# A change to a kernel

A Trainium2 kernel in Tile for eight cores. Each change is traced through the code before it is run; then its result is given, and at the end why.

## The inputs

From the reference program:

~~~python
D_MODEL = 1024
BATCH = 1
SEQ = 128
DEPTH = 1
DEC_BATCH = 1
DEC_SEQ = 512
PAST_LEN = 128
GRID_W = 64
N_HEADS = 8
HEAD_DIM = 64
D_NA = N_HEADS * HEAD_DIM
D_POOL = 512
POOL_WINDOWS = (2, 4, 8, 16)
N_POOL_GROUPS = len(POOL_WINDOWS)
POOL_GROUP = D_POOL // N_POOL_GROUPS
WIN_H = 8
WIN_W = 16
QB_W = 16
KB_W = 2 * QB_W
NQB = GRID_W // QB_W
D_FF = 2816
CONV_W = 3
Q_BLOCK = 128
EPS = 1e-6
NEG_INF = -1e30
D_IN = D_POOL + 3 * D_NA + 2 * D_MODEL
IN_SPLITS = (D_POOL, D_POOL + D_NA, D_POOL + 2 * D_NA, D_POOL + 3 * D_NA, D_POOL + 3 * D_NA + D_MODEL)
kernel_name = "hybrid_pool_natten_dit_step"
_drawn_inputs = setup_float32
def setup_float32(seed: int = 0) -> dict:
    key = jax.random.key(0)
    ks = jax.random.split(key, 24)
    def nrm(k, shape, scale):
        return jax.random.normal(k, shape, jnp.float32) * scale
    return {
        "x_prompt": nrm(ks[0], (BATCH, SEQ, D_MODEL), 1.0),
        "x_sample": nrm(ks[1], (DEC_BATCH, DEC_SEQ, D_MODEL), 1.0),
        "cache_k": nrm(ks[2], (DEC_BATCH, DEPTH, N_HEADS, PAST_LEN, HEAD_DIM), 1.0),
        "cache_v": nrm(ks[3], (DEC_BATCH, DEPTH, N_HEADS, PAST_LEN, HEAD_DIM), 1.0),
        "c": nrm(ks[4], (DEC_BATCH, D_MODEL), 1.0),
        "c_ctx": nrm(ks[5], (D_MODEL,), 1.0),
        "norm_mix_g": 1.0 + nrm(ks[6], (DEPTH, D_MODEL), 0.1),
        "norm_ffn_g": 1.0 + nrm(ks[7], (DEPTH, D_MODEL), 0.1),
        "w_mod": nrm(ks[8], (DEPTH, D_MODEL, 6 * D_MODEL), 0.5 * D_MODEL ** -0.5),
        "b_mod": nrm(ks[9], (DEPTH, 6 * D_MODEL), 0.02),
        "w_in": nrm(ks[10], (DEPTH, D_MODEL, D_IN), D_MODEL ** -0.5),
        "q_norm_g": 1.0 + nrm(ks[11], (DEPTH, HEAD_DIM), 0.1),
        "k_norm_g": 1.0 + nrm(ks[12], (DEPTH, HEAD_DIM), 0.1),
        "pool_w": nrm(ks[13], (DEPTH, N_POOL_GROUPS, POOL_GROUP, POOL_GROUP), POOL_GROUP ** -0.5),
        "pool_scale": 1.0 + nrm(ks[14], (DEPTH, D_POOL), 0.1),
        "na_rpb": nrm(ks[15], (DEPTH, N_HEADS, 2 * WIN_H - 1, 2 * WIN_W - 1), 0.1),
        "w_pool_proj": nrm(ks[16], (DEPTH, D_POOL, D_MODEL), D_POOL ** -0.5),
        "w_na_proj": nrm(ks[17], (DEPTH, D_NA, D_MODEL), D_NA ** -0.5),
        "w_o": nrm(ks[18], (DEPTH, D_MODEL, D_MODEL), D_MODEL ** -0.5),
        "w_up": nrm(ks[19], (DEPTH, D_MODEL, 2 * D_FF), D_MODEL ** -0.5),
        "ffn_conv_w": nrm(ks[20], (DEPTH, CONV_W, 2 * D_FF), CONV_W ** -0.5),
        "ffn_conv_b": nrm(ks[21], (DEPTH, 2 * D_FF), 0.02),
        "w_down": nrm(ks[22], (DEPTH, D_FF, D_MODEL), D_FF ** -0.5),
    }
def setup_float32(seed=0):
    import zlib
    import numpy as np
    out = dict(_drawn_inputs(seed))
    spreads = {}
    factors = {'cache_k': 6.131,
     'cache_v': 4.911,
     'q_norm_g': 8.0,
     'pool_scale': 3.989,
     'na_rpb': 8.0,
     'ffn_conv_b': 8.0}
    for name, (base, spread) in spreads.items():
        noise = np.random.default_rng([zlib.crc32(name.encode()), seed]).standard_normal(out[name].shape)
        drawn = base * np.exp(spread * noise) if base else spread * noise
        out[name] = jnp.asarray(drawn.astype(out[name].dtype))
    for name, factor in factors.items():
        out[name] = (out[name] * factor).astype(out[name].dtype)
    return out
def setup_inputs():
    return {k: jnp.asarray(v).astype(jnp.bfloat16) for k, v in setup_float32(0).items()}
~~~

## The kernel

This version passes the check below.

~~~python
import ml_dtypes
import numpy as np
from concourse import mybir
import concourse.bass as bass
N_CORES = 8
ALL = ("core_a", "core_b", "hbm")
F32 = mybir.dt.float32
BF = mybir.dt.bfloat16
AF = mybir.ActivationFunctionType
OP = mybir.AluOpType
AX = mybir.AxisListType
EPS = 1e-6
BAND = (0, 8, 24, 32)
EOFF = (16, 8, 8, 0)
POOLW = (2, 4, 8, 16)
BCH = (0, 1, 3, 4)
PTOT = 3 * 256 + 128
FW = (128, 128, 96)
def input_shard_spec():
    return {
        "x_prompt": (None, ALL, None),
        "x_sample": (None, ALL, None),
        "cache_k": (None, None, ALL, None, None),
        "cache_v": (None, None, ALL, None, None),
        "na_rpb": (None, ALL, None, None),
    }
def _pool_mat(L, w):
    t = np.arange(L)
    lo = np.clip(t - w // 2, 0, L)
    hi = np.clip(t + w - w // 2, 0, L)
    s = np.arange(L)[:, None]
    a = ((s >= lo[None]) & (s < hi[None])).astype(np.float32) / (hi - lo)[None].astype(np.float32)
    return a - np.eye(L, dtype=np.float32)
def _perm():
    ch, r, c = np.meshgrid(np.arange(8), np.arange(8), np.arange(8), indexing="ij")
    return (r * 64 + ch * 8 + c).reshape(-1)
def _row_perm():
    m = np.zeros((128, 128), np.float32)
    for r in range(8):
        for q in range(2):
            for c in range(8):
                m[127 - (r * 16 + q * 8 + c), q * 64 + r * 8 + c] = 1.0
    return m
def _pool_table():
    out = np.zeros((N_CORES, 128, PTOT), np.float32)
    for r in range(N_CORES):
        w = POOLW[r // 2]
        a = _pool_mat(512, w)
        perm = _perm()
        a = a[perm][:, perm]
        for n, i in enumerate((0, 1, 3)):
            for b in range(4):
                ch = (2 * i - 1 + b) % 8
                out[r, :, 256 * n + 64 * b:256 * n + 64 * b + 64] = a[128 * i:128 * i + 128, 64 * ch:64 * ch + 64]
        out[r, :, 768:896] = _pool_mat(128, w)
    return out.astype(ml_dtypes.bfloat16)
def _parity():
    out = np.zeros((N_CORES, 128, 1), np.float32)
    for r in range(N_CORES):
        out[r, 64 * (r % 2):64 * (r % 2) + 64] = 1.0
    return out
def _consts():
    out = np.zeros((128, 384), np.float32)
    out[:, 0:128] = np.eye(128)
    out[:, 128:256] = _row_perm()
    out[:, 256:384] = _mask_table().reshape(128, 128)
    return out.astype(ml_dtypes.bfloat16)
def _mask_table():
    out = np.zeros((128, 4, 32), np.float32)
    for n in range(4):
        for c in range(16):
            qc = 16 * n + c
            ws = min(max(qc - 8, 0), 48)
            kc = BAND[n] + np.arange(32)
            out[15 - c::16, n, :] = np.where((kc >= ws) & (kc < ws + 16), 0.0, -1e30)[None]
    return out
def kernel(tc, ins, outs):
    nc = tc.nc
    G = [list(range(N_CORES))]
    PE, ACT, DVE, POOL, SP = nc.tensor, nc.scalar, nc.vector, nc.gpsimd, nc.sync
    w_in, w_mod, w_up, w_down = ins["w_in"], ins["w_mod"], ins["w_up"], ins["w_down"]
    pool_tab = nc.inline_tensor(_pool_table(), name="pool_tab")
    const_tab = nc.inline_tensor(_consts(), name="const_tab")
    par_tab = nc.inline_tensor(_parity(), name="par_tab")
    rpb_pad = nc.dram_tensor("rpb_pad", [1, 608], BF)
    def gate(inst, after):
        tc.add_manual_dep(inst.ins, after.ins.name, mybir.DependencyInfo(mybir.DependencyClass.Sync, mybir.DependencyReason.DATA), reason="order")
    with (
        tc.sbuf_pool(name="sb", bufs=1) as sb,
        tc.sbuf_pool(name="wk", bufs=2) as wk,
        tc.psum_pool(name="ps", bufs=1) as ps,
        tc.manual_schedule(),
    ):
        def t(shape, dt, name, tag=None):
            return sb.tile(shape, dt, name=name, tag=tag or name)
        def pmm(name, shape=(128, 512), dt=F32):
            return ps.tile(list(shape), dt, name=name, tag="b", bufs=8)
        psm = pmm
        hist = []
        def load(out, src, after=None):
            d = SP.dma_start(out=out, in_=src)
            if after is not None:
                gate(d, after)
            return d
        def bload(out, src, after=None, depth=4):
            d = load(out, src, after)
            if depth and len(hist) >= depth:
                gate(d, hist[-depth])
            hist.append(d)
            return d
        ACT.preload_act_table_set("natural_log_exp_and_others")
        cTr = t([128, 2, 8], BF, "cTr")
        POOL.dma_start(out=cTr[:, 0], in_=ins["c"][0].rearrange("(p k) -> p k", p=128))
        POOL.dma_start(out=cTr[:, 1], in_=ins["c_ctx"].rearrange("(p k) -> p k", p=128))
        x_tok = t([80, 1024], BF, "x_tok")
        SP.dma_start(out=x_tok[0:64], in_=ins["x_sample"][0])
        pid = SP.partition_id()
        ACT.dma_start(out=x_tok[64:80], in_=ins["x_prompt"][0])
        consts = t([128, 384], BF, "consts")
        ACT.dma_start(out=consts[:], in_=const_tab[:])
        rpb_row = t([1, 608], BF, "rpb_row")
        DVE.memset(rpb_row[:], 0.0)
        ACT.dma_start(out=rpb_row[:, 64:64 + 465], in_=ins["na_rpb"][0].rearrange("h a b -> h (a b)"))
        ident, rperm = consts[:, 0:128], consts[:, 128:256]
        msk = consts[:, 256:384].rearrange("p (n c) -> p n c", n=4)
        m1 = t([128, 8, 256], BF, "m1", "big0")
        load(m1[:], w_mod[0, :, bass.ds(pid * 256, 256)].rearrange("(p k) c -> p k c", p=128))
        rows2 = t([56, 128], BF, "rows2")
        load(rows2[0:48], ins["b_mod"][0].rearrange("(k p) -> k p", p=128))
        load(rows2[48:56], ins["norm_mix_g"][0].rearrange("(k p) -> k p", p=128))
        wqk = t([128, 8, 128], BF, "wqk")
        for j in range(2):
            load(wqk[:, :, 64 * j:64 * j + 64], w_in[0, :, bass.ds(pid * 64 + 512 + 512 * j, 64)].rearrange("(k p) c -> p k c", p=128))
        load(rpb_pad[:], rpb_row[:])
        epsc = t([128, 1], F32, "epsc")
        DVE.memset(epsc[:], EPS)
        crow = t([24, 128], BF, "crow")
        POOL.memset(crow[:], 0.0)
        cv = t([128, 128], BF, "cv")
        cv_tok = t([128, 64], BF, "cv_tok")
        par = t([128, 1], F32, "par")
        bdiag = t([128, 128], BF, "bdiag")
        POOL.memset(bdiag[:], 0.0)
        POOL.memset(bdiag[0:64, 0:64], 1.0 / 64)
        POOL.memset(bdiag[64:128, 64:128], 1.0 / 64)
        qT = t([128, 640], BF, "qT")
        kT = t([128, 640], BF, "kT")
        POOL.memset(qT[64:128], 0.0)
        POOL.memset(kT[64:128], 0.0)
        ckT = t([128, 128], BF, "ckT")
        POOL.memset(ckT[64:128], 0.0)
        vt = t([128, 8, 128], BF, "vt")
        pt = t([128, 5, 128], BF, "pt")
        ones = t([128, 128], BF, "ones")
        POOL.memset(ones[:], 1.0 / 1024)
        cTe = t([128, 2, 8], F32, "cTe")
        cT = t([128, 8, 2], BF, "cT")
        sqx = t([80, 1024], BF, "sqx")
        ssx = t([80, 2], F32, "ssx")
        rsx = t([80, 1], F32, "rsx")
        ACT.activation(sqx[:, 0:512], x_tok[:, 0:512], AF.Square, accum_out=ssx[:, 0:1])
        DVE.scalar_tensor_tensor(sqx[:, 512:1024], x_tok[:, 512:1024], 1.0, x_tok[:, 512:1024], OP.mult, OP.mult, accum_out=ssx[:, 1:2])
        DVE.tensor_scalar(ssx[:, 1:2], ssx[:, 1:2], 1.0 / 1024, EPS, OP.mult, OP.add)
        ACT.activation(cTe[:], cTr[:], AF.Exp, scale=-1.0)
        ACT.activation(rsx[:], ssx[:, 0:1], AF.Ln, scale=1.0 / 1024, bias=ssx[:, 1:2])
        ACT.activation(rsx[:], rsx[:], AF.Exp, scale=-0.5)
        DVE.tensor_scalar(cTe[:], cTe[:], 1.0, None, OP.add)
        DVE.reciprocal(cTe[:], cTe[:])
        DVE.tensor_tensor(cT[:].rearrange("p k c -> p c k"), cTr[:], cTe[:], OP.mult)
        dx = t([80, 80], BF, "dx")
        DVE.tensor_scalar(dx[:], ident[0:80, 0:80], rsx[:], None, OP.mult)
        mod1_ps = psm("mod1_ps", (128, 2, 2))
        for c in range(2):
            for k in range(8):
                PE.matmul(mod1_ps[:, c], lhsT=m1[:, k, 128 * c:128 * c + 128], rhs=cT[:, k], start=(k == 0), stop=(k == 7))
        xnT = t([128, 8, 80], BF, "xnT")
        mod1 = t([128, 4], F32, "mod1")
        mod1_evac = DVE.tensor_copy(mod1[:], mod1_ps[:].rearrange("p a b -> p (a b)"))
        for h in range(2):
            xp = psm(f"xnT_ps{h}", (128, 4, 80))
            for k in range(4):
                PE.matmul(xp[:, k], lhsT=x_tok[:, 512 * h + 128 * k:512 * h + 128 * k + 128], rhs=dx[:], start=True, stop=True)
            if h == 0:
                DVE.tensor_copy(xnT[:, 0:4], xp[:])
            else:
                xn_evac = ACT.activation(xnT[:, 4:8], xp[:], AF.Copy)
        xne = [t([128, 8, 2, 80], BF, f"xne{j}", f"he{j}") for j in range(4)]
        mod1e = t([128, 8, 4], F32, "mod1e")
        v2_ps = psm("v2_ps", (128, 56), BF)
        PE.transpose(v2_ps[:], rows2[:], ident[0:56, 0:56])
        v2 = t([128, 56], F32, "v2")
        DVE.tensor_copy(v2[:], v2_ps[:])
        with tc.collective(replica_groups=G, shared_outs=[mod1e[:]] + [e[:] for e in xne], sems=5) as cc:
            for j in (4, 0, 1, 2, 3):
                if j == 4:
                    inc = cc.remote_dma_broadcast_einops(mod1e[:], mod1[:], remote_sem=cc.sems[4], repeat="R p f -> S p R f")
                    cc.wait_inc(cc.sems[4], inc, acquire=[mod1e[:]])
                else:
                    inc = cc.remote_dma_broadcast_einops(xne[j][:].rearrange("p r a b -> p r (a b)"), xnT[:, 2 * j:2 * j + 2].rearrange("p a b -> p (a b)"), remote_sem=cc.sems[j], repeat="R p f -> S p R f")
                    cc.wait_inc(cc.sems[j], inc, acquire=[xne[j][:]])
        et = t([128, 266], BF, "et")
        base = rpb_pad[:]
        load(et[:], bass.AP(base.tensor, base.offset + 48, [[31, 8], [1, 16], [1, 266]]), after=xn_evac)
        eb = et[:]
        ck_tok = t([128, 64], BF, "ck_tok")
        load(ck_tok[:], ins["cache_k"][0, 0, 0])
        load(cv_tok[:], ins["cache_v"][0, 0, 0])
        wvp = t([128, 8, 128], BF, "wvp")
        load(wvp[:, :, 0:64], w_in[0, :, bass.ds(pid * 64 + 1536, 64)].rearrange("(k p) c -> p k c", p=128))
        load(wvp[:, :, 64:128], w_in[0, :, bass.ds(pid * 64, 64)].rearrange("(k p) c -> p k c", p=128))
        rows3 = t([13, 128], BF, "rows3")
        load(rows3[12:13, 0:64], ins["q_norm_g"][:])
        load(rows3[12:13, 64:128], ins["k_norm_g"][:])
        wg = t([128, 8, 256], BF, "wg", "big1")
        for j in range(2):
            bload(wg[:, 4 * j:4 * j + 4], w_in[0, 512 * j:512 * j + 512, bass.ds(pid * 256 + 2048, 256)].rearrange("(k p) c -> p k c", p=128), depth=0)
        load(par[:], par_tab[bass.ds(pid, 1)].rearrange("o p f -> (o p) f"))
        load(rows3[0:8], ins["norm_ffn_g"][0].rearrange("(k p) -> k p", p=128))
        load(rows3[8:12], ins["pool_scale"][0].rearrange("(k p) -> k p", p=128))
        ptab = t([128, PTOT], BF, "ptab")
        bload(ptab[:], pool_tab[bass.ds(pid, 1)].rearrange("o p f -> (o p) f"))
        wpl = t([128, 4, 128], BF, "wpl")
        bload(wpl[:], ins["pool_w"][0].rearrange("g c d -> c g d"))
        m2 = t([128, 8, 384], BF, "m2")
        for j in range(2):
            bload(m2[64 * j:64 * j + 64], w_mod[0, 512 * j:512 * j + 512, bass.ds(pid * 384 + 2048, 384)].rearrange("(p k) c -> p k c", p=64))
        wpp = t([128, 4, 1024], BF, "wpp")
        for j in range(2):
            for q in (2 * j, 2 * j + 1):
                bload(wpp[:, q], ins["w_pool_proj"][0, 128 * q:128 * q + 128])
        wnp = t([128, 4, 1024], BF, "wnp")
        for j in range(2):
            for q in (2 * j, 2 * j + 1):
                bload(wnp[:, q], ins["w_na_proj"][0, 128 * q:128 * q + 128])
        wo = t([128, 8, 1024], BF, "wo")
        for j in range(4):
            for q in range(2):
                bload(wo[:, 4 * q:4 * q + 4, 256 * j:256 * j + 256], ins["w_o"][0, 512 * q:512 * q + 512, 256 * j:256 * j + 256].rearrange("(k p) c -> p k c", p=128))
        wu = t([128, 8, 2, 352], BF, "wu")
        for j in range(3):
            for h in range(2):
                bload(wu[:, 2 * j:2 * j + 2, h], w_up[0, 256 * j:256 * j + 256, bass.ds(pid * 352 + 2816 * h, 352)].rearrange("(k p) c -> p k c", p=128))
        for h in range(2):
            for (src, nt, r0) in ((ins["ffn_conv_w"], 3, 0), (ins["ffn_conv_b"], 1, 9)):
                s = src[0] if nt == 3 else src
                b = pid * 352 + 2816 * h
                for i in range(3):
                    q = 12 * h + r0 + nt * i
                    load(crow[q:q + nt, 0:FW[i]], s[:, bass.ds(b + 128 * i, FW[i])])
        v2b = v2[:].unsqueeze(2)
        msum = t([128, 16, 2], F32, "msum")
        DVE.tensor_tensor(msum[:], mod1e[:].rearrange("p r (c s) -> p (r c) s", c=2), v2b[:, 0:16].broadcast_to([128, 16, 2]), OP.add)
        sc1 = t([128, 8, 2], F32, "sc1")
        DVE.tensor_scalar(sc1[:], msum[:, 8:16], 1.0, None, OP.add)
        DVE.tensor_tensor(sc1[:], sc1[:], v2b[:, 48:56].broadcast_to([128, 8, 2]), OP.mult)
        hS = t([128, 8, 512], BF, "hS", "big2")
        hP = t([128, 8, 128], BF, "hP")
        for k in range(8):
            e = xne[k // 2]
            DVE.tensor_scalar(hS[:, k].rearrange("p (h r c) -> p r h c", h=8, r=8), e[:, :, k % 2, 0:64].rearrange("p r (h c) -> p r h c", h=8), sc1[:, k, 0:1], msum[:, k, 0:1], OP.mult, OP.add)
            ACT.activation(hP[:, k].rearrange("p (r u) -> p r u", r=8), e[:, :, k % 2, 64:80], AF.Identity, scale=sc1[:, k, 1:2], bias=msum[:, k, 1:2])
        qk_s = pmm("qk_s")
        qk_p = pmm("qk_p", (128, 128))
        for k in range(8):
            PE.matmul(qk_s[:], lhsT=wqk[:, k], rhs=hS[:, k], start=(k == 0), stop=(k == 7))
            PE.matmul(qk_p[:], lhsT=wqk[:, k], rhs=hP[:, k], start=(k == 0), stop=(k == 7))
        sqk = t([128, 640], BF, "sqk")
        rqk = t([128, 640], F32, "rqk")
        ms = psm("ms_s"), psm("ms_p", (128, 128))
        p3 = ((qk_s, ms[0], 0, 256, 0), (qk_s, ms[0], 256, 256, 256), (qk_p, ms[1], 0, 128, 512))
        vp_s = pmm("vp_s", (128, 4, 128))
        vp_p = psm("vp_p", (128, 128))
        v_ps = pmm("v_ps", (128, 3, 64))
        def vp_mm(i):
            for k in range(8):
                PE.matmul(vp_s[:, i], lhsT=hS[:, k, 128 * i:128 * i + 128], rhs=wvp[:, k], start=(k == 0), stop=(k == 7))
        def v_mm(i):
            for k in range(8):
                PE.matmul(v_ps[:, i], lhsT=hS[:, k, 128 * i + 64:128 * i + 192], rhs=wvp[:, k, 0:64], start=(k == 0), stop=(k == 7))
        def sq(n):
            (z, m_, lo, L, d) = p3[n]
            ACT.activation(sqk[:, d:d + L], z[:, lo:lo + L], AF.Square)
        def msm(n):
            (z, m_, lo, L, d) = p3[n]
            PE.matmul(m_[:, lo:lo + L], lhsT=bdiag[:], rhs=sqk[:, d:d + L], start=True, stop=True)
        def rst(n):
            (z, m_, lo, L, d) = p3[n]
            ACT.activation(rqk[:, d:d + L], m_[:, lo:lo + L], AF.Ln, bias=epsc[:])
            ACT.activation(rqk[:, d:d + L], rqk[:, d:d + L], AF.Exp, scale=-0.5)
        def qkn(n):
            (z, m_, lo, L, d) = p3[n]
            DVE.scalar_tensor_tensor(kT[0:64, d:d + L], z[64:128, lo:lo + L], gqk[64:128], rqk[64:128, d:d + L], OP.mult, OP.mult)
            DVE.scalar_tensor_tensor(qT[0:64, d:d + L], z[0:64, lo:lo + L], gqk[0:64], rqk[0:64, d:d + L], OP.mult, OP.mult)
        bias = t([128, 4, 256], BF, "bias")
        ckT_ps = psm("ckT_ps", (64, 128), BF)
        for n in range(3):
            sq(n)
        v3_ps = psm("v3_ps", (128, 13), BF)
        PE.transpose(v3_ps[:], rows3[:], ident[0:13, 0:13])
        v3 = t([128, 13], F32, "v3")
        DVE.tensor_copy(v3[:], v3_ps[:])
        gqk = t([128, 1], F32, "gqk")
        DVE.tensor_scalar(gqk[0:64], v3[0:64, 12:13], 0.125, None, OP.mult)
        DVE.tensor_copy(gqk[64:128], v3[64:128, 12:13])
        PE.transpose(ckT_ps[:], ck_tok[:], ident)
        DVE.tensor_copy(ckT[0:64], ckT_ps[:])
        DVE.tensor_copy(cv[:].rearrange("p (h c) -> p h c", h=2), cv_tok[:].unsqueeze(1).broadcast_to([128, 2, 64]))
        for n in range(4):
            DVE.tensor_tensor(bias[:, n, 0:256].rearrange("p (h r c) -> p r h c", h=4, r=8), bass.AP(eb.tensor, eb.offset + EOFF[n], [eb.ap[0], [31, 8], [8, 4], [1, 8]]), msk[:, n, :].rearrange("p (h c) -> p h c", h=4).unsqueeze(1).broadcast_to([128, 8, 4, 8]), OP.add)
        vp_mm(0)
        msm(0)
        rst(0)
        qkn(0)
        vp_mm(1)
        msm(1)
        msm(2)
        rst(2)
        rst(1)
        qkn(2)
        qkn(1)
        vp_mm(2)
        vp_mm(3)
        for k in range(8):
            PE.matmul(vp_p[:], lhsT=hP[:, k], rhs=wvp[:, k], start=(k == 0), stop=(k == 7))
        for n in range(3):
            v_mm(n)
        def twice(z):
            return z.unsqueeze(z.ndim - 1).broadcast_to(list(z.shape[:-1]) + [2, z.shape[-1]])
        def halves(d):
            return d.rearrange("p a (h c) -> p a h c", h=2)
        naS = t([128, 8, 80], BF, "naS")
        naR = t([128, 8, 80], BF, "naR")
        naC = t([128, 4, 80], BF, "naC")
        plC = t([128, 4, 80], BF, "plC")
        kvS = t([128, 128], BF, "kvS")
        st = {}
        def att_s(n):
            W = 384 if n < 4 else 128
            s_ps = psm(f"s_ps{n}", (128, W))
            if n < 4:
                qa = qT[:, 128 * n:128 * n + 128]
                ka = kT[:, 64 * BCH[n]:64 * BCH[n] + 256]
                PE.matmul(s_ps[:, 0:256], lhsT=rperm, rhs=bias[:, n], start=True, stop=False)
                PE.matmul(s_ps[:, 0:256], lhsT=qa, rhs=ka, start=False, stop=True)
                PE.matmul(s_ps[:, 256:384], lhsT=qa, rhs=ckT[:], start=True, stop=True)
            else:
                PE.matmul(s_ps[:], lhsT=qT[:, 512:640], rhs=kT[:, 512:640], start=True, stop=True)
            nm = wk.tile([128, 1], F32, name="nm")
            DVE.reduce_max(nm[:], s_ps[:], axis=AX.X, negate=True)
            pr = wk.tile([128, W], BF, name="pr")
            rs = wk.tile([128, 1], F32, name="rs")
            ACT.activation(pr[:], s_ps[:], AF.Exp, bias=nm[:], accum_out=rs[:])
            st[n] = (W, pr, rs)
        def att_d(n):
            W, pr, rs = st[n]
            DVE.reciprocal(rs[:], rs[:])
            dg = wk.tile([128, 128], BF, name="dg")
            DVE.tensor_scalar(dg[:], ident, rs[:], None, OP.mult)
            st[n] = (W, pr, dg)
        def att_t(n):
            W, pr, dg = st[n]
            pT_ps = psm(f"pT_ps{n}", (128, W))
            for j in range(W // 128):
                PE.matmul(pT_ps[:, 128 * j:128 * j + 128], lhsT=pr[:, 128 * j:128 * j + 128], rhs=dg[:], start=True, stop=True)
            pT = wk.tile([128, W], BF, name="pT")
            ACT.activation(pT[:], pT_ps[:], AF.Copy)
            st[n] = pT
        def att_o(n):
            pT = st[n]
            o_ps = psm(f"o_ps{n}", (128, 128))
            vs = [vt[:, BCH[n]], vt[:, BCH[n] + 2], cv[:]] if n < 4 else [vt[:, 7]]
            for j, v in enumerate(vs):
                PE.matmul(o_ps[:], lhsT=v, rhs=pT[:, 128 * j:128 * j + 128], start=(j == 0), stop=(j == len(vs) - 1))
            if n < 4:
                DVE.tensor_scalar(naS[:, :, 16 * n:16 * n + 16].rearrange("p r (h c) -> p r h c", h=2), o_ps[:].rearrange("p (h r c) -> p r h c", h=2, r=8), par[:], None, OP.mult)
            else:
                DVE.tensor_scalar(naS[:, :, 64:80], o_ps[:].rearrange("p (r u) -> p r u", r=8), par[:], None, OP.mult)
        gS = t([128, 8, 2, 80], BF, "gS", "pt0")
        gR = t([128, 8, 2, 80], BF, "gR", "pt1")
        gates = []
        def gate_mm(a, b):
            for i in range(a, b):
                c, k = i // 8, i % 8
                if k == 0:
                    gates.append((pmm(f"g_s{c}"), pmm(f"g_p{c}", (128, 128))))
                g_s, g_p = gates[c]
                PE.matmul(g_s[:], lhsT=wg[:, k, 128 * c:128 * c + 128], rhs=hS[:, k], start=(k == 0), stop=(k == 7))
                PE.matmul(g_p[:], lhsT=wg[:, k, 128 * c:128 * c + 128], rhs=hP[:, k], start=(k == 0), stop=(k == 7))
                if k == 7:
                    ACT.activation(gS[:, :, c, 0:64].rearrange("p r (h c) -> p r h c", h=8), g_s[:].rearrange("p (h r c) -> p r h c", h=8, r=8), AF.Copy)
                    DVE.tensor_copy(gS[:, :, c, 64:80], g_p[:].rearrange("p (r u) -> p r u", r=8))
        O = (0, 4, 1, 2, 3)
        att_s(O[0])
        ACT.activation(halves(vt[:, 0:7:2]), twice(vp_s[:, :, 0:64]), AF.Copy)
        ACT.activation(halves(vt[:, 1:6:2]), twice(v_ps[:]), AF.Copy)
        att_s(O[1])
        att_d(O[0])
        att_d(O[1])
        DVE.tensor_copy(halves(pt[:, 0:4]), twice(vp_s[:, :, 64:128]))
        DVE.tensor_copy(halves(pt[:, 4:5]), twice(vp_p[:, 64:128].unsqueeze(1)))
        DVE.tensor_copy(halves(vt[:, 7:8]), twice(vp_p[:, 0:64].unsqueeze(1)))
        pl_s = pmm("pl_s")
        pl_p = psm("pl_p", (128, 128))
        plS = t([128, 8, 80], BF, "plS")
        plR = t([128, 8, 80], BF, "plR")
        def pool_mm():
            first = True
            for i in (1, 2, 0, 3):
                c0 = 2 * i - 1
                ti = (0, 1, 1, 2)[i]
                runs = [(0, c0, 4)] if 0 <= c0 <= 4 else ([(0, 7, 1), (1, 0, 3)] if c0 < 0 else [(0, 5, 3), (3, 0, 1)])
                for (b, ch, cnt) in runs:
                    PE.matmul(pl_s[:, 64 * ch:64 * (ch + cnt)], lhsT=pt[:, i], rhs=ptab[:, 256 * ti + 64 * b:256 * ti + 64 * (b + cnt)], start=first, stop=(i == 3), skip_group_check=True)
                    first = False
            PE.matmul(pl_p[:], lhsT=pt[:, 4], rhs=ptab[:, 768:896], start=True, stop=True)
        def pool_out():
            DVE.tensor_scalar(plS[:, :, 0:64].rearrange("p r (h c) -> p r h c", h=8), pl_s[:].rearrange("p (h r c) -> p r h c", h=8, r=8), par[:], None, OP.mult)
            DVE.tensor_scalar(plS[:, :, 64:80], pl_p[:].rearrange("p (r u) -> p r u", r=8), par[:], None, OP.mult)
        mod2 = t([128, 6], F32, "mod2")
        def mod2_mm():
            mod2_ps = psm("mod2_ps", (128, 3, 2))
            for c in range(3):
                for k in range(8):
                    PE.matmul(mod2_ps[:, c], lhsT=m2[:, k, 128 * c:128 * c + 128], rhs=cT[:, k], start=(k == 0), stop=(k == 7))
            DVE.tensor_copy(mod2[:], mod2_ps[:].rearrange("p a b -> p (a b)"))
        gate_mm(0, 4)
        for i in range(5):
            att_t(O[i])
            if i + 2 < 5:
                att_s(O[i + 2])
            if i == 1:
                pool_mm()
            if i == 2:
                mod2_mm()
            gate_mm(4 + 3 * i, min(7 + 3 * i, 16))
            att_o(O[i])
            if i + 2 < 5:
                att_d(O[i + 2])
            if i == 1:
                pool_out()
        ACT.preload_act_table_set("sigmoid_and_others")
        mod2e = t([128, 8, 6], F32, "mod2e")
        with tc.collective(replica_groups=G, shared_outs=[plR[:], mod2e[:], naR[:], gR[:]], sems=4) as cc:
            inc = cc.remote_dma_broadcast_einops(plR[:], plS[:], remote_sem=cc.sems[0], rearrange="R p S f -> S p R f")
            cc.wait_inc(cc.sems[0], inc, acquire=[plR[:]])
            inc = cc.remote_dma_broadcast_einops(mod2e[:], mod2[:], remote_sem=cc.sems[1], repeat="R p f -> S p R f")
            cc.wait_inc(cc.sems[1], inc, acquire=[mod2e[:]])
            inc = cc.remote_dma_broadcast_einops(gR[:].rearrange("p r c u -> p r (c u)"), gS[:].rearrange("p r c u -> p r (c u)"), remote_sem=cc.sems[2], rearrange="R p S f -> S p R f")
            cc.wait_inc(cc.sems[2], inc, acquire=[gR[:]])
            inc = cc.remote_dma_broadcast_einops(naR[:], naS[:], remote_sem=cc.sems[3], rearrange="R p S f -> S p R f")
            cc.wait_inc(cc.sems[3], inc, acquire=[naR[:]])
        m2s = t([128, 24, 2], F32, "m2s")
        cf1 = t([128, 8, 2], F32, "cf1")
        gax = t([128, 8, 80], F32, "gax")
        sfx = t([128, 8, 80], F32, "sfx")
        cfx = t([128, 8, 80], F32, "cfx")
        xT = t([128, 8, 80], BF, "xT")
        xT_ps = psm("xT_ps", (128, 8, 80), BF)
        for k in range(8):
            PE.transpose(xT_ps[:, k], x_tok[:, 128 * k:128 * k + 128], ident[0:80, 0:80])
        DVE.tensor_copy(xT[:], xT_ps[:])
        mx_ps = psm("mx_ps", (128, 4, 80))
        mixed = t([128, 4, 80], BF, "mixed")
        DVE.tensor_tensor(plC[:], plR[:, 0:8:2], plR[:, 1:8:2], OP.add)
        for g in range(4):
            PE.matmul(mx_ps[:, g], lhsT=wpl[:, g], rhs=plC[:, g], start=True, stop=True)
        for g in range(4):
            DVE.tensor_scalar(mixed[:, g], mx_ps[:, g], v3[:, 8 + g:9 + g], None, OP.mult)
        sg = t([128, 16, 80], BF, "sg")
        gRv = gR[:].rearrange("p r c u -> p (r c) u")
        for q in range(4):
            ACT.activation(sg[:, 4 * q:4 * q + 4], gRv[:, 4 * q:4 * q + 4], AF.Sigmoid)
        ACT.preload_act_table_set("natural_log_exp_and_others")
        ag = t([128, 8, 80], F32, "ag", "x1c")
        bg = t([128, 8, 80], F32, "bg")
        mT = t([128, 8, 80], BF, "mT")
        for q in range(2):
            a_ps = psm(f"a_ps{q}", (128, 4, 80))
            for j in range(4):
                for g in range(4):
                    PE.matmul(a_ps[:, j], lhsT=wpp[:, g, 512 * q + 128 * j:512 * q + 128 * j + 128], rhs=mixed[:, g], start=(g == 0), stop=(g == 3))
            DVE.tensor_tensor(ag[:, 4 * q:4 * q + 4], a_ps[:], sg[:, 4 * q:4 * q + 4], OP.mult)
        v2b_ = v2[:].unsqueeze(2)
        DVE.tensor_tensor(m2s[:], mod2e[:].rearrange("p r (c s) -> p (r c) s", c=3), v2b_[:, 16:40].broadcast_to([128, 24, 2]), OP.add)
        DVE.tensor_scalar(cf1[:], m2s[:, 16:24], 1.0, None, OP.add)
        DVE.tensor_tensor(cf1[:], cf1[:], v3[:].unsqueeze(2)[:, 0:8].broadcast_to([128, 8, 2]), OP.mult)
        for (dst, src) in ((gax, m2s[:, 0:8]), (cfx, cf1[:]), (sfx, m2s[:, 8:16])):
            POOL.tensor_copy(dst[:, :, 0:64], src[:, :, 0:1].broadcast_to([128, 8, 64]))
            POOL.tensor_copy(dst[:, :, 64:80], src[:, :, 1:2].broadcast_to([128, 8, 16]))
        DVE.tensor_tensor(naC[:], naR[:, 0:8:2], naR[:, 1:8:2], OP.add)
        for q in range(2):
            b_ps = psm(f"b_ps{q}", (128, 4, 80))
            for j in range(4):
                for h in range(4):
                    PE.matmul(b_ps[:, j], lhsT=wnp[:, h, 512 * q + 128 * j:512 * q + 128 * j + 128], rhs=naC[:, h], start=(h == 0), stop=(h == 3))
            DVE.tensor_tensor(bg[:, 4 * q:4 * q + 4], b_ps[:], sg[:, 8 + 4 * q:12 + 4 * q], OP.mult)
            DVE.tensor_tensor(mT[:, 4 * q:4 * q + 4], bg[:, 4 * q:4 * q + 4], ag[:, 4 * q:4 * q + 4], OP.add)
        x1 = t([128, 8, 80], F32, "x1")
        sq1 = t([128, 8, 80], BF, "sq1")
        x1c = t([128, 8, 80], F32, "x1c")
        ss_ps = psm("ss_ps", (128, 80))
        for q in range(4):
            o2_ps = psm(f"o2_ps{q}", (128, 2, 80))
            sl = slice(2 * q, 2 * q + 2)
            for j in range(2):
                for k in range(8):
                    PE.matmul(o2_ps[:, j], lhsT=wo[:, k, 256 * q + 128 * j:256 * q + 128 * j + 128], rhs=mT[:, k], start=(k == 0), stop=(k == 7))
            DVE.tensor_tensor(x1[:, sl], o2_ps[:], gax[:, sl], OP.mult)
            DVE.tensor_tensor(x1[:, sl], x1[:, sl], xT[:, sl], OP.add)
            ACT.activation(sq1[:, sl], x1[:, sl], AF.Square)
            POOL.tensor_tensor(x1c[:, sl], x1[:, sl], cfx[:, sl], OP.mult)
            if q:
                for k in range(2 * q - 2, 2 * q):
                    PE.matmul(ss_ps[:], lhsT=ones[:], rhs=sq1[:, k], start=(k == 0), stop=False)
        for k in range(6, 8):
            PE.matmul(ss_ps[:], lhsT=ones[:], rhs=sq1[:, k], start=False, stop=(k == 7))
        r1 = t([128, 80], F32, "r1")
        ACT.activation(r1[:], ss_ps[:], AF.Ln, bias=epsc[:])
        ACT.activation(r1[:], r1[:], AF.Exp, scale=-0.5)
        ACT.preload_act_table_set("silu_and_others")
        h2s = [t([128, 2, 80], BF, f"h2s{j}") for j in range(4)]
        h2e = [t([128, 8, 2, 80], BF, f"h2e{j}", f"he{j}") for j in range(4)]
        h2i = []
        for j in range(4):
            sl = slice(2 * j, 2 * j + 2)
            DVE.tensor_tensor(x1c[:, sl], x1c[:, sl], r1[:].unsqueeze(1).broadcast_to([128, 2, 80]), OP.mult)
            h2i.append(DVE.tensor_tensor(h2s[j][:], x1c[:, sl], sfx[:, sl], OP.add))
        x1b = t([128, 8, 80], BF, "x1b")
        DVE.tensor_copy(x1b[:], x1[:])
        with tc.collective(replica_groups=G, shared_outs=[e[:] for e in h2e], sems=4) as cc:
            for j in range(4):
                inc = cc.remote_dma_broadcast_einops(h2e[j][:].rearrange("p r a b -> p r (a b)"), h2s[j][:].rearrange("p a b -> p (a b)"), remote_sem=cc.sems[j], repeat="R p f -> S p R f")
                cc.wait_inc(cc.sems[j], inc, acquire=[h2e[j][:]])
        for h in range(2):
            bload(wu[:, 6:8, h], w_up[0, 768:1024, bass.ds(pid * 352 + 2816 * h, 352)].rearrange("(k p) c -> p k c", p=128), after=h2i[1] if h == 0 else None)
        m3 = t([128, 8, 128], BF, "m3")
        bload(m3[:], w_mod[0, :, bass.ds(pid * 128 + 5120, 128)].rearrange("(p k) c -> p k c", p=128))
        wd = t([128, 3, 1024], BF, "wd")
        bload(wd[:, 0:2], w_down[0, bass.ds(pid * 352, 256)].rearrange("(k p) c -> p k c", p=128))
        bload(wd[0:96, 2], w_down[0, bass.ds(pid * 352 + 256, 96)])
        cT2_ps = psm("cT2_ps", (128, 24), BF)
        PE.transpose(cT2_ps[:], crow[:], ident[0:24, 0:24])
        cvt = t([128, 24], F32, "cvt")
        DVE.tensor_copy(cvt[:], cT2_ps[:])
        act = t([128, 3, 640], BF, "act")
        mod3_ps = psm("mod3_ps", (128, 2))
        mod3 = t([128, 2], F32, "mod3")
        mod3e = t([128, 8, 2], F32, "mod3e")
        kvR = t([128, 8, 128], BF, "kvR")
        gf = t([128, 8, 2], F32, "gf")
        def conv(i, h, u_s, u_p):
            w = FW[i]
            w0, w1, w2 = (cvt[0:w, 12 * h + 3 * i + j:12 * h + 3 * i + j + 1] for j in range(3))
            cb = cvt[0:w, 12 * h + 9 + i:12 * h + 10 + i]
            cacc = wk.tile([128, 640], F32, name=f"cacc{h}")
            cfin = wk.tile([128, 640], BF if h else F32, name=f"cfin{h}")
            ta = wk.tile([128, 128], F32, name=f"ta{h}")
            tb = wk.tile([128, 128], F32, name=f"tb{h}")
            ACT.activation(cacc[0:w, 0:512], u_s[0:w], AF.Identity, bias=cb, scale=w1)
            ACT.activation(cacc[0:w, 512:640], u_p[h][0:w], AF.Identity, bias=cb, scale=w1)
            ACT.activation(ta[0:w], u_p[h][0:w], AF.Copy, scale=w0)
            ACT.activation(tb[0:w], u_p[h][0:w], AF.Copy, scale=w2)
            DVE.scalar_tensor_tensor(cacc[0:w, 1:512], u_s[0:w, 0:511], w0, cacc[0:w, 1:512], OP.mult, OP.add)
            DVE.scalar_tensor_tensor(cfin[0:w, 0:511], u_s[0:w, 1:512], w2, cacc[0:w, 0:511], OP.mult, OP.add)
            POOL.tensor_tensor(cacc[0:w, 513:640], ta[0:w, 0:127], cacc[0:w, 513:640], OP.add)
            POOL.tensor_tensor(cfin[0:w, 512:639], tb[0:w, 1:128], cacc[0:w, 512:639], OP.add)
            POOL.tensor_copy(cfin[0:w, 639:640], cacc[0:w, 639:640])
            POOL.tensor_copy(cfin[0:w, 511:512], cacc[0:w, 511:512])
            return cfin
        for i in range(3):
            w = FW[i]
            u_s = [pmm(f"u_s{h}{i}") for h in range(2)]
            u_p = [pmm(f"u_p{h}{i}", (128, 128)) for h in range(2)]
            def up(h, k):
                e = h2e[k // 2]
                lw = wu[:, k, h, 128 * i:128 * i + w]
                PE.matmul(u_s[h][0:w], lhsT=lw, rhs=e[:, :, k % 2, 0:64], start=(k == 0), stop=(k == 7))
                PE.matmul(u_p[h][0:w], lhsT=lw, rhs=e[:, :, k % 2, 64:80], start=(k == 0), stop=(k == 7))
            if i == 0:
                for k in range(8):
                    for h in range(2):
                        up(h, k)
                cfs = [conv(i, h, u_s[h], u_p) for h in range(2)]
            else:
                cfs = []
                for h in range(2):
                    for k in range(8):
                        up(h, k)
                    cfs.append(conv(i, h, u_s[h], u_p))
            sl_a = wk.tile([128, 640], BF, name="sl_a")
            ACT.activation(sl_a[0:w], cfs[0][0:w], AF.Silu)
            DVE.tensor_tensor(act[0:w, i], sl_a[0:w], cfs[1][0:w], OP.mult)
            if i == 0:
                kn_ps = psm("kn_ps", (128, 128), BF)
                PE.transpose(kn_ps[:], kT[:, 512:640], ident)
                DVE.tensor_copy(kvS[:, 0:64], kn_ps[:, 0:64])
                DVE.tensor_copy(kvS[:, 64:128], vt[:, 7, 0:64])
                for k in range(8):
                    PE.matmul(mod3_ps[:], lhsT=m3[:, k], rhs=cT[:, k], start=(k == 0), stop=(k == 7))
                DVE.tensor_copy(mod3[:], mod3_ps[:])
                with tc.collective(replica_groups=G, shared_outs=[mod3e[:], kvR[:]], sems=2) as cc:
                    inc = cc.remote_dma_broadcast_einops(mod3e[:], mod3[:], remote_sem=cc.sems[0], repeat="R p f -> S p R f")
                    cc.wait_inc(cc.sems[0], inc, acquire=[mod3e[:]])
                    inc = cc.remote_dma_broadcast_einops(kvR[:], kvS[:], remote_sem=cc.sems[1], repeat="R p f -> S p R f")
                    cc.wait_inc(cc.sems[1], inc, acquire=[kvR[:]])
                SP.dma_start(out=outs[2][0, 0].rearrange("h t d -> t h d"), in_=kvR[:, :, 0:64])
                SP.dma_start(out=outs[3][0, 0].rearrange("h t d -> t h d"), in_=kvR[:, :, 64:128])
        DVE.tensor_tensor(gf[:], mod3e[:], v2b[:, 40:48].broadcast_to([128, 8, 2]), OP.add)
        part = [t([128, 8, 2, 80], BF, f"part{j}", f"pt{j}") for j in range(4)]
        recv = [t([128, 8, 2, 80], BF, f"recv{j}", f"he{j}") for j in range(4)]
        ys = [t([80, 256], BF, f"ys{j}") for j in range(4)]
        ye01 = [t([80, 8, 256], BF, f"ye{j}", f"big{j}")[:] for j in range(2)]
        ye23 = t([80, 2, 8, 256], BF, "ye23", "big2")
        ye = ye01 + [ye23[:, j] for j in range(2)]
        def down(i, k):
            w = FW[k]
            c = 4 * half + i
            lw = wd[0:w, k, 128 * c:128 * c + 128]
            PE.matmul(y_s[i][:], lhsT=lw, rhs=act[0:w, k, 0:512], start=(k == 0), stop=(k == 2))
            PE.matmul(y_p[i][:], lhsT=lw, rhs=act[0:w, k, 512:640], start=(k == 0), stop=(k == 2))
        def evac(i):
            c = 4 * half + i
            p_ = part[c // 2][:, :, c % 2]
            ACT.activation(p_[:, :, 0:64], y_s[i][:].rearrange("p (r u) -> p r u", r=8), AF.Copy, scale=gf[:, c, 0:1])
            DVE.tensor_scalar(p_[:, :, 64:80], y_p[i][:].rearrange("p (r u) -> p r u", r=8), gf[:, c, 1:2], None, OP.mult)
        def exchange_piece(cc, j):
            inc = cc.remote_dma_broadcast_einops(recv[j][:].rearrange("p r a b -> p r (a b)"), part[j][:].rearrange("p r a b -> p r (a b)"), remote_sem=cc.sems[j], rearrange="R p S f -> S p R f")
            cc.wait_inc(cc.sems[j], inc, acquire=[recv[j][:]])
        def finish_piece(j):
            yt = psm(f"yt{j}", (80, 256))
            for a in range(2):
                d = yt[:, 128 * a:128 * a + 128]
                PE.matmul(d, lhsT=x1b[:, 2 * j + a], rhs=ident, start=True, stop=False)
                for r in range(8):
                    PE.matmul(d, lhsT=recv[j][:, r, a], rhs=ident, start=False, stop=(r == 7))
            DVE.tensor_copy(ys[j][:], yt[:])
        def gather_piece(cc, j):
            inc = cc.remote_dma_broadcast_einops(ye[j], ys[j][:], remote_sem=cc.sems[4 + j], repeat="R p f -> S p R f")
            cc.wait_inc(cc.sems[4 + j], inc, acquire=[ye[j]])
        def store(j):
            cols = slice(256 * j, 256 * j + 256)
            SP.dma_start(out=outs[1][0].rearrange("(r p) n -> p r n", r=8)[:, :, cols], in_=ye[j][0:64])
            SP.dma_start(out=outs[0][0].rearrange("(r p) n -> p r n", r=8)[:, :, cols], in_=ye[j][64:80])
        with tc.collective(replica_groups=G, shared_outs=[r_[:] for r_ in recv] + ye, sems=8) as cc:
            for half in range(2):
                y_s, y_p = [], []
                def alloc(i):
                    y_s.append(pmm(f"y_s{4 * half + i}"))
                    y_p.append(pmm(f"y_p{4 * half + i}", (128, 128)))
                if half == 0:
                    for i in range(4):
                        alloc(i)
                        for k in range(2):
                            down(i, k)
                for i in range(4):
                    if half == 1:
                        alloc(i)
                        for k in range(2):
                            down(i, k)
                    down(i, 2)
                    evac(i)
                    if i % 2:
                        exchange_piece(cc, 2 * half + i // 2)
                    if half == 1 and i % 2:
                        finish_piece(i // 2)
                        gather_piece(cc, i // 2)
                        store(i // 2)
            for j in range(2, 4):
                finish_piece(j)
                gather_piece(cc, j)
                store(j)
~~~

## The check

Each version is built for the chip and then run in the instruction-level simulator with its race detector on. The run must end, and the outputs must be finite and agree with the reference within bounds. A version can fail by a data race, a semaphore race, a deadlock, NaN or inf, wrong values, a read of memory that it has not written, or a refusal by the build. The simulator fills memory that was never written with NaN and refuses most reads of bytes that still belong to an earlier tile. Tile gives a tile its slot at its first write; tiles of one tag take their slots in the order in which the code first writes them, while other ready work may be reordered; a deadlock over slots is found when the kernel is built.

## Change 1, to the kernel above

~~~diff
--- before.py
+++ after.py
@@ -94,7 +94,13 @@
         def t(shape, dt, name, tag=None):
             return sb.tile(shape, dt, name=name, tag=tag or name)
         def pmm(name, shape=(128, 512), dt=F32):
-            return ps.tile(list(shape), dt, name=name, tag="b", bufs=8)
+            return ps.tile(list(shape), dt, name=name, tag="b", bufs=6)
+        def pg(name, shape=(128, 512), dt=F32):
+            return ps.tile(list(shape), dt, name=name, tag="g", bufs=2)
+        def warm(n):
+            w_ps = pmm("w_ps")
+            for i in range(n):
+                PE.matmul(w_ps[:], lhsT=bdiag[:], rhs=hS[:, i % 8], start=True, stop=True)
         psm = pmm
         hist = []
         def load(out, src, after=None):
@@ -208,9 +214,10 @@
         wvp = t([128, 8, 128], BF, "wvp")
         load(wvp[:, :, 0:64], w_in[0, :, bass.ds(pid * 64 + 1536, 64)].rearrange("(k p) c -> p k c", p=128))
         load(wvp[:, :, 64:128], w_in[0, :, bass.ds(pid * 64, 64)].rearrange("(k p) c -> p k c", p=128))
-        rows3 = t([13, 128], BF, "rows3")
-        load(rows3[12:13, 0:64], ins["q_norm_g"][:])
-        load(rows3[12:13, 64:128], ins["k_norm_g"][:])
+        rows3 = t([12, 128], BF, "rows3")
+        rowq = t([1, 128], BF, "rowq")
+        load(rowq[:, 0:64], ins["q_norm_g"][:])
+        load(rowq[:, 64:128], ins["k_norm_g"][:])
         wg = t([128, 8, 256], BF, "wg", "big1")
         for j in range(2):
             bload(wg[:, 4 * j:4 * j + 4], w_in[0, 512 * j:512 * j + 512, bass.ds(pid * 256 + 2048, 256)].rearrange("(k p) c -> p k c", p=128), depth=0)
@@ -295,13 +302,11 @@
         ckT_ps = psm("ckT_ps", (64, 128), BF)
         for n in range(3):
             sq(n)
-        v3_ps = psm("v3_ps", (128, 13), BF)
-        PE.transpose(v3_ps[:], rows3[:], ident[0:13, 0:13])
-        v3 = t([128, 13], F32, "v3")
-        DVE.tensor_copy(v3[:], v3_ps[:])
+        vq_ps = psm("vq_ps", (128, 1), BF)
+        PE.transpose(vq_ps[:], rowq[:], ident[0:1, 0:1])
         gqk = t([128, 1], F32, "gqk")
-        DVE.tensor_scalar(gqk[0:64], v3[0:64, 12:13], 0.125, None, OP.mult)
-        DVE.tensor_copy(gqk[64:128], v3[64:128, 12:13])
+        DVE.tensor_scalar(gqk[0:64], vq_ps[0:64], 0.125, None, OP.mult)
+        DVE.tensor_copy(gqk[64:128], vq_ps[64:128])
         PE.transpose(ckT_ps[:], ck_tok[:], ident)
         DVE.tensor_copy(ckT[0:64], ckT_ps[:])
         DVE.tensor_copy(cv[:].rearrange("p (h c) -> p h c", h=2), cv_tok[:].unsqueeze(1).broadcast_to([128, 2, 64]))
@@ -316,14 +321,7 @@
         msm(2)
         rst(2)
         rst(1)
-        qkn(2)
-        qkn(1)
         vp_mm(2)
-        vp_mm(3)
-        for k in range(8):
-            PE.matmul(vp_p[:], lhsT=hP[:, k], rhs=wvp[:, k], start=(k == 0), stop=(k == 7))
-        for n in range(3):
-            v_mm(n)
         def twice(z):
             return z.unsqueeze(z.ndim - 1).broadcast_to(list(z.shape[:-1]) + [2, z.shape[-1]])
         def halves(d):
@@ -382,7 +380,7 @@
             for i in range(a, b):
                 c, k = i // 8, i % 8
                 if k == 0:
-                    gates.append((pmm(f"g_s{c}"), pmm(f"g_p{c}", (128, 128))))
+                    gates.append((pg(f"g_s{c}"), pg(f"g_p{c}", (128, 128))))
                 g_s, g_p = gates[c]
                 PE.matmul(g_s[:], lhsT=wg[:, k, 128 * c:128 * c + 128], rhs=hS[:, k], start=(k == 0), stop=(k == 7))
                 PE.matmul(g_p[:], lhsT=wg[:, k, 128 * c:128 * c + 128], rhs=hP[:, k], start=(k == 0), stop=(k == 7))
@@ -391,10 +389,17 @@
                     DVE.tensor_copy(gS[:, :, c, 64:80], g_p[:].rearrange("p (r u) -> p r u", r=8))
         O = (0, 4, 1, 2, 3)
         att_s(O[0])
+        qkn(2)
+        vp_mm(3)
+        for k in range(8):
+            PE.matmul(vp_p[:], lhsT=hP[:, k], rhs=wvp[:, k], start=(k == 0), stop=(k == 7))
+        att_s(O[1])
+        for n in range(3):
+            v_mm(n)
+        att_d(O[0])
         ACT.activation(halves(vt[:, 0:7:2]), twice(vp_s[:, :, 0:64]), AF.Copy)
+        qkn(1)
         ACT.activation(halves(vt[:, 1:6:2]), twice(v_ps[:]), AF.Copy)
-        att_s(O[1])
-        att_d(O[0])
         att_d(O[1])
         DVE.tensor_copy(halves(pt[:, 0:4]), twice(vp_s[:, :, 64:128]))
         DVE.tensor_copy(halves(pt[:, 4:5]), twice(vp_p[:, 64:128].unsqueeze(1)))
@@ -428,11 +433,16 @@
             att_t(O[i])
             if i + 2 < 5:
                 att_s(O[i + 2])
+            if i < 3:
+                gate_mm(4 + 4 * i, 8 + 4 * i)
             if i == 1:
                 pool_mm()
-            if i == 2:
+            if i == 3:
                 mod2_mm()
-            gate_mm(4 + 3 * i, min(7 + 3 * i, 16))
+                v3_ps = psm("v3_ps", (128, 12), BF)
+                PE.transpose(v3_ps[:], rows3[:], ident[0:12, 0:12])
+                v3 = t([128, 12], F32, "v3")
+                DVE.tensor_copy(v3[:], v3_ps[:])
             att_o(O[i])
             if i + 2 < 5:
                 att_d(O[i + 2])
@@ -443,10 +453,10 @@
         with tc.collective(replica_groups=G, shared_outs=[plR[:], mod2e[:], naR[:], gR[:]], sems=4) as cc:
             inc = cc.remote_dma_broadcast_einops(plR[:], plS[:], remote_sem=cc.sems[0], rearrange="R p S f -> S p R f")
             cc.wait_inc(cc.sems[0], inc, acquire=[plR[:]])
+            inc = cc.remote_dma_broadcast_einops(gR[:].rearrange("p r c u -> p r (c u)"), gS[:].rearrange("p r c u -> p r (c u)"), remote_sem=cc.sems[2], rearrange="R p S f -> S p R f")
+            cc.wait_inc(cc.sems[2], inc, acquire=[gR[:]])
             inc = cc.remote_dma_broadcast_einops(mod2e[:], mod2[:], remote_sem=cc.sems[1], repeat="R p f -> S p R f")
             cc.wait_inc(cc.sems[1], inc, acquire=[mod2e[:]])
-            inc = cc.remote_dma_broadcast_einops(gR[:].rearrange("p r c u -> p r (c u)"), gS[:].rearrange("p r c u -> p r (c u)"), remote_sem=cc.sems[2], rearrange="R p S f -> S p R f")
-            cc.wait_inc(cc.sems[2], inc, acquire=[gR[:]])
             inc = cc.remote_dma_broadcast_einops(naR[:], naS[:], remote_sem=cc.sems[3], rearrange="R p S f -> S p R f")
             cc.wait_inc(cc.sems[3], inc, acquire=[naR[:]])
         m2s = t([128, 24, 2], F32, "m2s")
@@ -474,12 +484,6 @@
         ag = t([128, 8, 80], F32, "ag", "x1c")
         bg = t([128, 8, 80], F32, "bg")
         mT = t([128, 8, 80], BF, "mT")
-        for q in range(2):
-            a_ps = psm(f"a_ps{q}", (128, 4, 80))
-            for j in range(4):
-                for g in range(4):
-                    PE.matmul(a_ps[:, j], lhsT=wpp[:, g, 512 * q + 128 * j:512 * q + 128 * j + 128], rhs=mixed[:, g], start=(g == 0), stop=(g == 3))
-            DVE.tensor_tensor(ag[:, 4 * q:4 * q + 4], a_ps[:], sg[:, 4 * q:4 * q + 4], OP.mult)
         v2b_ = v2[:].unsqueeze(2)
         DVE.tensor_tensor(m2s[:], mod2e[:].rearrange("p r (c s) -> p (r c) s", c=3), v2b_[:, 16:40].broadcast_to([128, 24, 2]), OP.add)
         DVE.tensor_scalar(cf1[:], m2s[:, 16:24], 1.0, None, OP.add)
@@ -487,14 +491,24 @@
         for (dst, src) in ((gax, m2s[:, 0:8]), (cfx, cf1[:]), (sfx, m2s[:, 8:16])):
             POOL.tensor_copy(dst[:, :, 0:64], src[:, :, 0:1].broadcast_to([128, 8, 64]))
             POOL.tensor_copy(dst[:, :, 64:80], src[:, :, 1:2].broadcast_to([128, 8, 16]))
+        a_ps = [psm(f"a_ps{q}", (128, 4, 80)) for q in range(2)]
+        for q in range(2):
+            for j in range(4):
+                for g in range(4):
+                    PE.matmul(a_ps[q][:, j], lhsT=wpp[:, g, 512 * q + 128 * j:512 * q + 128 * j + 128], rhs=mixed[:, g], start=(g == 0), stop=(g == 3))
+        DVE.tensor_tensor(ag[:, 0:4], a_ps[0][:], sg[:, 0:4], OP.mult)
         DVE.tensor_tensor(naC[:], naR[:, 0:8:2], naR[:, 1:8:2], OP.add)
-        for q in range(2):
-            b_ps = psm(f"b_ps{q}", (128, 4, 80))
-            for j in range(4):
+        DVE.tensor_tensor(ag[:, 4:8], a_ps[1][:], sg[:, 4:8], OP.mult)
+        warm(2)
+        for q in range(4):
+            b_ps = psm(f"b_ps{q}", (128, 2, 80))
+            sl = slice(2 * q, 2 * q + 2)
+            for j in range(2):
                 for h in range(4):
-                    PE.matmul(b_ps[:, j], lhsT=wnp[:, h, 512 * q + 128 * j:512 * q + 128 * j + 128], rhs=naC[:, h], start=(h == 0), stop=(h == 3))
-            DVE.tensor_tensor(bg[:, 4 * q:4 * q + 4], b_ps[:], sg[:, 8 + 4 * q:12 + 4 * q], OP.mult)
-            DVE.tensor_tensor(mT[:, 4 * q:4 * q + 4], bg[:, 4 * q:4 * q + 4], ag[:, 4 * q:4 * q + 4], OP.add)
+                    PE.matmul(b_ps[:, j], lhsT=wnp[:, h, 256 * q + 128 * j:256 * q + 128 * j + 128], rhs=naC[:, h], start=(h == 0), stop=(h == 3))
+            DVE.tensor_tensor(bg[:, sl], b_ps[:], sg[:, 8 + 2 * q:10 + 2 * q], OP.mult)
+            DVE.tensor_tensor(mT[:, sl], bg[:, sl], ag[:, sl], OP.add)
+        warm(2)
         x1 = t([128, 8, 80], F32, "x1")
         sq1 = t([128, 8, 80], BF, "sq1")
         x1c = t([128, 8, 80], F32, "x1c")
@@ -570,7 +584,7 @@
         for i in range(3):
             w = FW[i]
             u_s = [pmm(f"u_s{h}{i}") for h in range(2)]
-            u_p = [pmm(f"u_p{h}{i}", (128, 128)) for h in range(2)]
+            u_p = [pg(f"u_p{h}{i}", (128, 128)) for h in range(2)]
             def up(h, k):
                 e = h2e[k // 2]
                 lw = wu[:, k, h, 128 * i:128 * i + w]
@@ -617,7 +631,11 @@
             c = 4 * half + i
             lw = wd[0:w, k, 128 * c:128 * c + 128]
             PE.matmul(y_s[i][:], lhsT=lw, rhs=act[0:w, k, 0:512], start=(k == 0), stop=(k == 2))
-            PE.matmul(y_p[i][:], lhsT=lw, rhs=act[0:w, k, 512:640], start=(k == 0), stop=(k == 2))
+            if k == 2:
+                y_p[i] = pg(f"y_p{c}", (128, 128))
+                for kk in range(3):
+                    w = FW[kk]
+                    PE.matmul(y_p[i][:], lhsT=wd[0:w, kk, 128 * c:128 * c + 128], rhs=act[0:w, kk, 512:640], start=(kk == 0), stop=(kk == 2))
         def evac(i):
             c = 4 * half + i
             p_ = part[c // 2][:, :, c % 2]
@@ -643,10 +661,9 @@
             SP.dma_start(out=outs[0][0].rearrange("(r p) n -> p r n", r=8)[:, :, cols], in_=ye[j][64:80])
         with tc.collective(replica_groups=G, shared_outs=[r_[:] for r_ in recv] + ye, sems=8) as cc:
             for half in range(2):
-                y_s, y_p = [], []
+                y_s, y_p = [], {}
                 def alloc(i):
                     y_s.append(pmm(f"y_s{4 * half + i}"))
-                    y_p.append(pmm(f"y_p{4 * half + i}", (128, 128)))
                 if half == 0:
                     for i in range(4):
                         alloc(i)
~~~

### Trace

1. Hunks in diff order:
- `pmm` drops to `bufs=6` on tag "b"; `pg` adds tag "g" with `bufs=2`; `warm(n)` writes a tile `w_ps` from `bdiag` and `hS`.
- `rows3` shrinks to 12 rows; `rowq` [1,128] takes the q/k gains.
- `vq_ps` (128,1) BF replaces `v3_ps` as the source of `gqk`.
- `qkn(2)`, `qkn(1)`, `vp_mm(3)`, the `vp_p` loop and `v_mm` move.
- `g_s`/`g_p` go to "g"; `att_s(O[0])`, `att_s(O[1])` and `att_d` are interleaved with the moved calls.
- `gate_mm` ranges change; `mod2_mm` moves to i==3, joined by `v3` (12 columns).
- The gR exchange goes ahead of mod2e.
- `a_ps` moves after m2s/cf1; b_ps becomes four tiles of (128,2,80); `warm(2)` is added twice.
- `u_p` goes to "g"; `y_p` goes to "g", allocated in `down` at k==2.

2. Banks: each full fp32 tile is 512 × 4 = 2048 B, one bank. 6 + 2 = 8 banks, exactly PSUM's count, so space fits.

3. Does "b" rotate slots, or take any free one? Under strict rotation the earlier kernel would give its 24th tile `pl_p` the slot of its 16th, `g_s0`, whose last matmul (i=7, in `gate_mm(7, 10)`) follows `pool_mm()` on PE: a cycle in a kernel that passes. So slots come from the free ones, and live counts decide.

4. Live tiles of "b" in first-write order: mod1_ps, xnT_ps0, xnT_ps1, v2_ps, qk_s, qk_p, then vq_ps, ckT_ps, vp_s, ms_s, ms_p. The first four have evacuations written before vq_ps. At `msm(2)`: qk_s, qk_p, vp_s, ms_s, ms_p cannot yet be dropped, which is 5; vq_ps and ckT_ps have their readers (`gqk`, `ckT` copies) earlier in DVE order. `rst(2)`, `rst(1)` are the last reads of ms.

5. `att_s(O[0])`, s_ps0: qk_s, qk_p, vp_s, s_ps0 = 4. `qkn(2)` drops qk_p. vp_p: 4. s_ps4: 5. v_ps: at most qk_s, vp_s, s_ps0, vp_p, s_ps4, v_ps = 6, and s_ps0 already has both its readers, `reduce_max` and Exp, written. No first write needs a release that follows it on PE.

6. Do the early scores read normalised data? `att_s(0)` reads qT 0:128 and kT from 64*BCH[0]=0 to 256; `qkn(0)` wrote d=0, L=256. `att_s(4)` reads 512:640, written by `qkn(2)` just before. `att_s(1)` in trip i=0 reads kT 64:320, needing `qkn(1)`, which stands before the loop. n=3 reads kT 256:512, also covered. The zero halves come from the POOL memsets and the ckT tile from its copy.

7. Engine cycles there: DVE runs nm0, qkn(2), nm4, att_d(0), qkn(1). `att_d(0)` waits on Exp of 0, which follows `rst(1)` on ACT and needs s_ps0 from PE. The ACT copies of vp_s and v_ps follow `vp_mm(3)` and `v_mm` on PE; neither needs qkn(1). All edges point back in code order. vp_s columns 0..3 are complete before `vt[:, 0:7:2]` reads them; `vt[:,7]` and `pt` copies stay before the loop. vp_s is read by both ACT and DVE, a pair of engines on one bank that Tile serialises.

8. `vq_ps`: in [1,128], identity [1,1], out [128,1]. The Trainium skill's PSUM page says a 2-byte transpose writes whole words and pairs a last lone slot with zero; so one column at byte 0 is stored properly and the other half zeroed, inside a private bank. DVE reads it as bf16 at an aligned address, one PSUM input, legal. Gains: `tensor_scalar(gqk[0:64], vq_ps[0:64], 0.125...)` takes q, rows 64:128 take k, matching the two `load(rowq...)` halves.

9. `v3` with 12 columns: rows 0:8 are norm_ffn_g, 8:12 pool_scale, both loaded. Later reads are `v3[:, 8 + g:9 + g]`, at most column 11, and `[:, 0:8]`. Column 12 has no reader left. v3 is bound at i==3, before `mixed`.

10. Gates: (0,4), then i=0 (4,8), i=1 (8,12), i=2 (12,16): 16 products, no overlap. g_s0/g_p0 fill both "g" slots; i=7 emits both evacuations; at i=8 g_s1/g_p1 wait only for those. Trip i=1 on "b": pT_ps4, s_ps2, pl_s, pl_p, o_ps4 = 5. Trip 3: pT, mod2_ps, v3_ps, o_ps; `att_s` is not called.

11. Work tiles: pr, rs, nm, dg with two buffers; the third pr is written after `att_t(O[0])`, the third rs after `att_d(O[0])`, the third dg at the end of trip 0 after `att_t(O[0])`. Nothing is overtaken.

12. Collective order: each inc is paired with its own `cc.sems[i]` and acquire, the same on every core; mod2 and gS are both complete by program order before it. m2s now waits on mod2e before ag, and no sender depends on ag.

13. `a_ps` two tiles, then ag 0:4, naC, ag 4:8: mixed and sg exist. `warm(2)` reads `hS[:, 0..1]` and `bdiag`, both written; the closure finds hS at the call. hS shares "big2" with ye23, whose first write is the last collective, later. w_ps has only PE writers, so it frees on their completion. Does the unread tile hold a slot? Only until its writes complete, since nothing else accesses it.

14. b_ps: q=3, j=1 reaches wnp column 768+128+128=1024; sg reaches 10+6=16; mT 6:8. All eight chunks are covered before `o2_ps` reads mT.

15. FFN: i=0 takes u_p00, u_p10 in "g", read by ACT in `conv`, written before i=1's first `up`. u_p01 and u_p11 then need only those. "b" holds u_s plus kn_ps and mod3_ps, under 6.

16. Down: half 0 has four y_s, with perhaps two u_s draining = 6, their conv reads earlier. `down(i, 2)` binds `y_p[i]` (item assignment on a dict, so no local-name fault) and runs kk=0..2 with w=128,128,96; `lw` was taken before w changes. act[0:96,2] and wd[0:96,2] are written. y_p for i=2 waits on `evac(0)`, already emitted. Half 1: y_s4, y_s5, yt0 and so on stay low.

17. Weighing: the riskiest access is v_ps at the 6-slot peak, closed by s_ps0's readers written earlier in `att_s(O[0])`; next are the two "g" slots, closed by the evacuations at `k == 7` and `evac(i)`. No fault was found; the version is expected to pass.

Verdict before the run: it passes the check (chance of passing: 88 in 100).

### Result

The version passed the check.

## Why change 1 passed

A near version deadlocked:

~~~text
concourse.bass_interp.DeadlockException: Deadlock detected!
Tile y_p2_1173 (needed by I-1175, InstMatmult from kernel.py::634) is waiting for a slot of tag 'g' of pool 'ps' (bufs=2); all of that tag's slots are held by y_p0_1161, y_p1_1167.
If the tiles on a line above must be live at the same time, raise bufs= for their tag or give some of them another tag.
Core 0, ins I-1176, InstMatmult from kernel.py::633 deadlocked waiting for instruction I-1175, InstMatmult from kernel.py::634 to start in instruction I-1176
Core 0, ins I-1177, InstMatmult from kernel.py::634 deadlocked waiting for instruction I-1176, InstMatmult from kernel.py::633 to start in instruction I-1177
[cut]
~~~

From that version to this one:

~~~diff
--- before.py
+++ after.py
@@ -632,5 +632,9 @@
             lw = wd[0:w, k, 128 * c:128 * c + 128]
             PE.matmul(y_s[i][:], lhsT=lw, rhs=act[0:w, k, 0:512], start=(k == 0), stop=(k == 2))
-            PE.matmul(y_p[i][:], lhsT=lw, rhs=act[0:w, k, 512:640], start=(k == 0), stop=(k == 2))
+            if k == 2:
+                y_p[i] = pg(f"y_p{c}", (128, 128))
+                for kk in range(3):
+                    w = FW[kk]
+                    PE.matmul(y_p[i][:], lhsT=wd[0:w, kk, 128 * c:128 * c + 128], rhs=act[0:w, kk, 512:640], start=(kk == 0), stop=(kk == 2))
         def evac(i):
             c = 4 * half + i
@@ -658,8 +662,7 @@
         with tc.collective(replica_groups=G, shared_outs=[r_[:] for r_ in recv] + ye, sems=8) as cc:
             for half in range(2):
-                y_s, y_p = [], []
+                y_s, y_p = [], {}
                 def alloc(i):
                     y_s.append(pmm(f"y_s{4 * half + i}"))
-                    y_p.append(pg(f"y_p{4 * half + i}", (128, 128)))
                 if half == 0:
                     for i in range(4):
~~~

The tightest place is the small down-projection tile, moved to tag "g" with two slots. In half 0 the prologue runs `for i in range(4): alloc(i)` followed by `down(i, k)` for k = 0 and 1, and no `evac` stands in it.

In the near version `alloc` also made `y_p` from `pg`, and `down` wrote it at k = 0. The code therefore asks for the first writes of four tiles before `evac(0)`. The message shows the result: y_p2 waits for a slot of tag 'g' (bufs=2), all held by y_p0 and y_p1. Their last writes, `down(0, 2)` and `down(1, 2)`, come later in the code, behind the blocked matmul on PE, and their reads in `evac`, on DVE, wait for those writes.

Here `if k == 2:` creates `y_p[i] = pg(...)` and runs all three products at once, with `evac(i)` next. When y_p2 is first written, `evac(0)` is already emitted and waits only for work written before it, such as the matmuls of its chunk and `gf`. The prologue now holds only the four `y_s` tiles, of tag "b" with six slots.

The rule comes from the message and the stated check: tiles live at the same time must fit `bufs`, and a tile takes its slot at its first write.

The trace in hindsight. Step 16 decided it: `y_p` is bound at k == 2, and i=2 waits on `evac(0)`, already emitted.

Step 7 lists "DVE runs nm0, qkn(2), nm4, att_d(0), qkn(1)"; the copies into `vt[:, 0:7:2]` and `vt[:, 1:6:2]` run on ACT, those into `vt[:, 7:8]` and `pt` follow on DVE after `att_d(O[1])`, and the order agrees with the code. Step 5's peak recounts to six: qk_s, vp_s, s_ps0, vp_p, s_ps4, v_ps, with s_ps0's readers already written. Step 10's five also recounts, though o_ps0 may still be draining as a sixth; its reader is written before it. Step 12's "no sender depends on ag" holds only for its own collective: the later broadcast of `h2s` depends on `ag` through `mT` and `x1`.

Step 17 puts first "the riskiest access is v_ps at the 6-slot peak" and second the two "g" slots; the near version failed at the second, with `y_p` on two slots.

The pass settles the doubts over slots, `w_ps` and the one-column transpose in the simulator; on a chip, not run.

To carry over. When a tag is split and given fewer slots, count for each loop that opens several accumulators before any evacuation how many first writes precede the first release; here moving the first write to `down(i, 2)`, directly before `evac(i)`, kept that count within two.
